# A change to a kernel

A Trainium2 kernel in raw Bass. Each change is traced through the code before it is run; then its result is given, and at the end why.

## The inputs

From the reference program:

~~~python
D_MODEL = 1024
BATCH = 1
SEQ = 256
DEPTH = 2
HEAD_DIM = 64
RWKV_DIM = 3 * D_MODEL // 8
CONV_DIM = D_MODEL // 4
ATTN_DIM = D_MODEL - RWKV_DIM - CONV_DIM
RWKV_HEADS = RWKV_DIM // HEAD_DIM
CONV_GROUPS = CONV_DIM // HEAD_DIM
ATTN_HEADS = ATTN_DIM // HEAD_DIM
DECAY_LORA = 32
ICLR_LORA = 32
VRES_LORA = 16
GATE_LORA = 64
RWKV_IN = 3 * RWKV_DIM + DECAY_LORA + ICLR_LORA + GATE_LORA
CONV_IN = 3 * CONV_DIM
ATTN_IN = 3 * ATTN_DIM
N_IN = RWKV_IN + CONV_IN + ATTN_IN
CONV_WIDTH = 3
DILATED_PATTERNS = ((128, 1), (512, 4), (2048, 16))
ATTN_BLOCK = 128
DIL_SPAN = ATTN_BLOCK * 16
ROPE_THETA = 10000.0
D_FF = 3584
N_EXPERTS = 8
TOP_K = 2
MOE_BLOCK = 128
N_DENSE = (DEPTH + 1) // 2
N_MOE = DEPTH // 2
NORM_EPS = 1e-6
GN_EPS = 64e-5
kernel_name = 'hybrid_rwkv7_shortconv_dilatedattn_moe'
~~~

The reference program's inputs, by name, type and shape:

~~~text
x: float32 [1, 256, 1024]
mix_norm: float32 [2, 1024]
w_in: float32 [2, 1024, 3200]
tshift_mu: float32 [2, 1280]
vres_w_in: float32 [1, 1024, 16]
vres_mu: float32 [1, 16]
vres_v0: float32 [1, 384]
vres_v2: float32 [1, 16, 384]
decay_w0: float32 [2, 384]
decay_w2: float32 [2, 32, 384]
iclr_a0: float32 [2, 384]
iclr_a2: float32 [2, 32, 384]
gate_g2: float32 [2, 64, 384]
k_k: float32 [2, 384]
k_a: float32 [2, 384]
r_k: float32 [2, 6, 64]
ln_x_w: float32 [2, 384]
ln_x_b: float32 [2, 384]
conv_w: float32 [2, 3, 256]
conv_out_norm: float32 [2, 4, 64]
q_norm: float32 [2, 64]
k_norm: float32 [2, 64]
attn_out_norm: float32 [2, 6, 64]
w_o: float32 [2, 1024, 1024]
ffn_norm: float32 [2, 1024]
dense_wg: float32 [1, 1024, 3584]
dense_wu: float32 [1, 1024, 3584]
dense_wd: float32 [1, 3584, 1024]
router: float32 [1, 1024, 8]
moe_wg: float32 [1, 8, 1024, 3584]
moe_wu: float32 [1, 8, 1024, 3584]
moe_wd: float32 [1, 8, 3584, 1024]
~~~

## The kernel

This version passes the check below. Parts that the changes do not touch are left out, as marked.

~~~python
from collections import namedtuple
from contextlib import ExitStack
import numpy as np
import concourse.bass as bass
from concourse import mybir
F32 = mybir.dt.float32
F32R = mybir.dt.float32r
I32 = mybir.dt.int32
U32 = mybir.dt.uint32
U8 = mybir.dt.uint8
ALU = mybir.AluOpType
ACT = mybir.ActivationFunctionType
AX = mybir.AxisListType
P = 128
D = 1024
T = 256
L = 2
KT = D // P
RW = 384
NRT = RW // P
HEADS = 6
HD = 64
# ... lines 23 to 25 left out
NE = 8
C = 64
NC = T // C
CW = 512
NJ = F // CW
# ... lines 31 to 34 left out
PIECE = HALF // 2
PIECES = 4
TAIL = N_IN // CW
TAIL_COLS = N_IN + VRES - TAIL * CW
NORM_EPS = 1e-6
GN_EPS = 64e-5
DECAY = float(np.exp(-0.5))
SEL_ROWS = 12
SEL_STEP = 32
SEL_GROUPS = (3, 2)
# ... lines 45 to 51 left out
N_CONST = _at
# ... lines 53 to 59 left out
N_PARAM = _at
SEATS = tuple({"A": P, "B": C}[kind] for kind in "BABABAAB")
FULL = SEATS.count(P)
# ... lines 63 to 75 left out
        at, n = CONST_COLS[name]
# ... lines 77 to 90 left out
    seen = np.zeros((T, T))
# ... lines 92 to 97 left out
    place, at = np.zeros(NE), {P: 0, C: FULL}
# ... lines 99 to 120 left out
def decoder_trunk(nc, x, consts, masks, params, lora, vres_v2, w_in, w_tail, w_o, dense_wg, dense_wu, dense_wd,
                  router, gains, moe_wg, moe_wu, moe_wd, out):
    with ExitStack() as ctx:
        def sem(name):
# ... lines 125 to 130 stand in the diff
        spare = ctx.enter_context(nc.sbuf_tensor("spare", [P, EXTRA], F32))
        flag = ctx.enter_context(nc.sbuf_tensor("flag", [P, 1], I32))
        order_id = ctx.enter_context(nc.sbuf_tensor("order_id", [P, NE], I32))
        to_row = [ctx.enter_context(nc.sbuf_tensor(f"to_row{n}", [P, 1], U32)) for n in range(2)]
        w_hi = ctx.enter_context(nc.sbuf_tensor("w_hi", [P, PIECES, PIECE], F32R))
        w_lo = ctx.enter_context(nc.sbuf_tensor("w_lo", [P, PIECES, PIECE], F32R))
        acts_hi = ctx.enter_context(nc.sbuf_tensor("acts_hi", [P, KT * T], F32R))
        acts_lo = ctx.enter_context(nc.sbuf_tensor("acts_lo", [P, KT * T], F32R))
        with nc.sbuf_tensor("da", [P, 8 * T], F32R) as da:
            da_hi, da_lo = da[:, 0:4 * T], da[:, 4 * T:8 * T]
        late = ctx.enter_context(nc.sbuf_tensor("late", [P, HALF], F32))
        psum = ctx.enter_context(nc.psum_tensor("bank", [P, 8, 512], F32))
        bank = [psum[:, b, :] for b in range(8)]
        h_hi, h_lo = (a[:, :].rearrange("p (k t) -> p k t", k=KT) for a in (acts_hi, acts_lo))
# ... lines 145 to 149 left out
            def take(self, n):
                a = self.at
                self.at += n
                assert self.at <= self.size, (self.at, self.size)
                return self.ap[:, a:a + n]
        keep = Region(arena[:, :], ARENA)
# ... lines 156 to 160 left out
        xT = keep.take(KT * T).rearrange("p (k t) -> p k t", k=KT)
        hT = keep.take(KT * T).rearrange("p (k t) -> p k t", k=KT)
        small = keep.take(320)
        rms, eps, gn_eps = small[:, 300:302], small[:, 302:303], small[:, 303:304]
# ... lines 165 to 168 left out
        pT = keep.take(22 * T).rearrange("p (k t) -> p k t", k=22)
        v_att = keep.take(2 * RW).rearrange("p (b n) -> p b n", b=2)
        v_first = keep.take(NRT * T).rearrange("p (i t) -> p i t", i=NRT)
# ... lines 172 to 177 stand in the diff
        inv_w, a_gate, tmp1, tmp2 = [g.rearrange("p (i t) -> p i t", i=NRT) for g in gram]
        g_gate = keep.take(NRT * T).rearrange("p (i t) -> p i t", i=NRT)
# ... lines 180 to 184 left out
        head_rn = keep.take(T)
# ... lines 186 to 243 left out
        pv_tok = small[:, 208:208 + 2 * VRES].rearrange("p (b n) -> p b n", b=2)
# ... lines 245 to 250 stand in the diff
            if j == NJ - 1:
                return acts_hi[:, 0:4 * T], acts_lo[:, 0:4 * T]
            return da_hi, da_lo
        def const(name, rows=P):
            at, n = CONST_COLS[name]
            return cst[0:rows, at:at + n]
        def param(l, name, i=0):
            at = l * N_PARAM + PARAM_COLS[name][0] + i
            return prm[:, at:at + 1]
        def spread(ap, n):
            return ap.rearrange("p (a m) -> p a m", a=1).to_broadcast([ap.shape[0], n, ap.shape[1]])
# ... lines 262 to 295 left out
        x_in = sem("x_in")
# ... lines 297 to 299 left out
        params_in = sem("params_in")
# ... lines 301 to 304 left out
        pc_free = sem("pc_free")
        x_turned = sem("x_turned")
        x_kept = sem("x_kept")
        x_left = sem("x_left")
        warm_set = sem("warm_set")
        sq_ready = sem("sq_ready")
# ... lines 311 to 317 stand in the diff
        conv_ready = sem("conv_ready")
# ... lines 319 to 325 left out
        rn_ready = sem("rn_ready")
        h_ready = sem("h_ready")
        unit_done = sem("unit_done")
        pv_kept = sem("pv_kept")
        unit_kept = sem("unit_kept")
# ... lines 331 to 396 left out
        wo_done = sem("wo_done")
# ... lines 398 to 403 stand in the diff
        da_low = sem("da_low")
        x_ffn = sem("x_ffn")
# ... lines 406 to 435 left out
        dn_done = sem("dn_done")
# ... lines 437 to 440 left out
        CHUNKS = (4, 5, 6, 2, 0, 1, 3)
# ... lines 442 to 455 left out
        SPLIT_IN = (4, 5, 2, 0, 1)
# ... lines 457 to 465 left out
        DENSE0 = 4 * len(SPLIT_IN) + KT
# ... lines 467 to 481 left out
        ORDER = [("g", 0), ("u", 0)]
# ... lines 483 to 501 left out
        slot_of, count_of, before = [], [], []
# ... lines 503 to 514 left out
        PER_E = len(EXPERT)
# ... lines 516 to 518 left out
        PIECES_E = 2 * PER_E
# ... lines 520 to 526 left out
        place_of = {key: i for i, key in enumerate(ORDER)}
# ... lines 528 to 546 left out
        def half_cols(slot):
# ... lines 548 to 554 stand in the diff
        TURN_BANKS = (2, 3, 4, 5)
# ... lines 556 to 638 left out
        def _(pool):
            pool_steps = [0]
            def then(ins):
                pool_steps[0] += 1
                ins.then_inc(pool_step, 1)
                pool.wait_ge(pool_step, pool_steps[0])
# ... lines 645 to 667 left out
            for l in range(L):
# ... lines 669 to 676 left out
                for n, mask in ((1, "strict"), (3, "incl")):
                    pool.tensor_tensor(by_six(gram[n]), by_six(gram[n]), spread(const(mask), 2 * HEADS),
                                       ALU.mult).then_inc(raw_masked, 1)
# ... lines 680 to 685 stand in the diff
                pool.indirect_dma_start(out, bass.IndirectOffsetOnAxis(index[:, :], 0), rows, None,
                                        compute_op=ALU.add).then_inc(rows_out, 16)
                pool.wait_ge(rows_out, 16 * (done + 1))
# ... lines 689 to 707 left out
        def _(pe):
# ... lines 709 to 724 left out
            def three(out_, a_hi, a_lo, b_hi, b_lo, first, final, **kw):
                pe.matmul(out_, a_hi, b_hi, start=first, stop=False, **kw)
                pe.matmul(out_, a_hi, b_lo, start=False, stop=False, **kw)
                return pe.matmul(out_, a_lo, b_hi, start=False, stop=final, **kw)
            def high_first(out_, weight_hi, weight_lo, hi, lo, low, first):
                if low:
                    pe.matmul(out_, weight_hi, lo, start=False, stop=False, skip_group_check=True)
                else:
                    pe.matmul(out_, weight_hi, hi, start=first, stop=False, skip_group_check=True)
                    pe.matmul(out_, weight_lo, hi, start=False, stop=False, skip_group_check=True)
# ... lines 735 to 747 stand in the diff
                pe.wait_ge(ms_ready, n + 1)
                for b in range(2):
                    last = mm(bank[SUM_BANKS[n]][:, T + b * P:T + (b + 1) * P], rms[:, b:b + 1].to_broadcast([P, P]), ident)
                last.then_inc(rn_ready, 1)
# ... lines 752 to 768 left out
            def head_spread(n, n_tiles, banks):
                pe.wait_ge(hs_root, n + 1)
                for t in by_group(n, n_tiles):
                    g = group_of(n, t)
                    at = (t // 2 if n % 2 else t % 2) * T
                    rows = slice(SEL_STEP * g, SEL_STEP * g + SEL_ROWS)
                    ins = mm(bank[banks[g]][:, at:at + T], selout[rows, t, :], head_rn[rows, :])
                    if last_of_group(n, t, n_tiles):
                        ins.then_inc(hs_bc, 1)
            def project(l, place, kind, n, first, final, u):
# ... lines 779 to 793 left out
                for k in range(KT):
# ... lines 795 to 800 stand in the diff
                                     k == 0, k == KT - 1)
                    elif kind == "cm":
                        c0 = n % 4 * P
                        last = mm(b[:, 0:T], w[:, c0:c0 + P], hT[:, k, :], k == 0, k == KT - 1)
                    else:
                        wide = P + VRES if l else P
# ... lines 807 to 812 stand in the diff
                        seen = max(bank_place(l, us0 + i)[2] for i in range(len(mine)))
                        if seen:
                            pe.wait_ge(unit_kept, UNIT0[l] + seen)
# ... lines 816 to 832 stand in the diff
                            o = bank[b][:, at:at + T]
# ... lines 834 to 844 stand in the diff
# ... lines 845 to 1121 left out
            def turn_output(l):
                pe.wait_ge(on_ready, l + 1)
                pe.wait_ge(o_ready, HEADS * l + HEADS)
                for i in range(NRT):
                    for b in range(2):
                        at = i % 2 * T + b * P
                        last = pe.transpose(bank[(4, 3)[i // 2]][:, at:at + P],
# ... lines 1129 to 1138 stand in the diff
                    pe.wait_ge(inputs_in, 16 * N_INPUTS)
                    lora_products(l, (("w", (4, 5)), ("a", (6, 7))))
                def lora_g():
                    pe.wait_ge(lora_kept, LORA0[l] + 1)
                    lora_products(l, (("g", (4, 5)),))
                def lora_v():
                    if l:
# ... lines 1146 to 1152 stand in the diff
                    if ch in TOGETHER:
# ... lines 1154 to 1176 left out
                for j in range(4):
# ... lines 1178 to 1182 left out
                    else:
# ... lines 1184 to 1208 stand in the diff
                                        if low:
                                            pe.wait_ge(h_low, KT + 1)
# ... lines 1211 to 1226 stand in the diff
                            last_ = three_w(bank[4 + dt // 2][:, dt % 2 * T:dt % 2 * T + T],
                                            w_hi[:, q, ws], w_lo[:, q, ws],
# ... lines 1229 to 1232 left out
                    def down(j, pieces=range(4)):
                        pe.wait_ge(da_low, j + 1)
                        for q in pieces:
                            pe.wait_ge(lo_ready, DENSE0 + 4 * place_of[("d", j)] + q + 1)
                            down_piece(j, q, range(KT)).then_inc(pc_free, 1)
                    def last_down():
                        down(NJ - 1, range(0, 2))
                        pe.wait_ge(lo_ready, DENSE0 + PIECES_E)
# ... lines 1241 to 1257 stand in the diff
                        if kind == "d" and j == NJ - 1:
# ... lines 1259 to 1455 left out
        def _(act):
            steps = [0]
            def then(ins):
                steps[0] += 1
                ins.then_inc(act_step, 1)
                act.wait_ge(act_step, steps[0])
            def copy(o, i, **kw):
# ... lines 1463 to 1469 stand in the diff
                    n = halves[("in", l, ch, q // 2)]
                    if q % 2 == 0:
                        act.wait_ge(ring_in[slot_of[n]], count_of[n])
                    act.wait_ge(pc_free, IN0[l, ch] + q + 1)
                    copy(w_hi[:, q, :], ring[:, slot_of[n], q % 2 * PIECE:(q % 2 + 1) * PIECE]).then_inc(hi_ready, 1)
            def split_out(l, i):
# ... lines 1476 to 1478 left out
                act.wait_ge(pc_free, WO0[l] + i + 1)
                copy(w_hi[:, i % 4, :], ring[:, slot_of[n], k % 2 * PIECE:(k % 2 + 1) * PIECE]).then_inc(hi_ready, 1)
            def keep_rows(hf):
                act.wait_ge(pe_turned, hf + 1)
                for b in range(2):
                    act.activation(hT[:, 4 * hf + 2 * b:4 * hf + 2 * b + 2, :].rearrange("p k t -> p (k t)"), bank[ROWS_BANKS[hf][b]][:, :], ACT.Square,
# ... lines 1485 to 1526 stand in the diff
                act.activation(head_rn[rows, :], head_rn[rows, :], ACT.Sqrt).then_inc(hs_root, 1)
            def keep_unit(l, kind, n):
# ... lines 1529 to 1535 left out
                else:
                    if l:
                        copy(pv_tok[:, n, :], b[:, P:P + VRES]).then_inc(pv_kept, 1)
                    ins = copy(v_att[:, n, 2 * P:3 * P], b[:, 0:P])
                ins.then_inc(unit_kept, 1)
            def keep_pair(l, ch, kind, n):
# ... lines 1542 to 1548 stand in the diff
                    src = bank[banks[i // 2]][:, i % 2 * T:i % 2 * T + T]
# ... lines 1550 to 1658 left out
            def dense_split(kind, j, pieces=range(4)):
                for q in pieces:
                    n = halves[(kind, 0, j, q // 2)]
                    if q % 2 == 0:
                        act.wait_ge(ring_in[slot_of[n]], count_of[n])
                    act.wait_ge(pc_free, DENSE0 + 4 * place_of[(kind, j)] + q + 1)
                    copy(w_hi[:, q, :], ring[:, slot_of[n], q % 2 * PIECE:(q % 2 + 1) * PIECE]).then_inc(
                        hi_ready, 1)
            def split(kind, j, seen, pieces=range(4)):
                for q in pieces:
# ... lines 1669 to 1672 left out
                    act.wait_ge(pc_free, seen.pieces + (MOE0 + c + 1))
                    raw = slot_tile(seen.slots[h])[:, c % 2 * PIECE:(c % 2 + 1) * PIECE]
                    copy(w_hi[:, q, :], raw).then_inc(hi_ready, 1)
# ... lines 1676 to 1692 stand in the diff
                act.activation(sq_qk, pT[:, 16:22, :], ACT.Square).then_inc(qk_sq, 1)
# ... lines 1694 to 1730 left out
                if l:
                    act.dma_start(gain_rows, gains).then_inc(gain_in, 16)
                    for hf in range(2):
                        keep_rows(hf)
# ... lines 1735 to 1760 stand in the diff
                        dense_high(j - 1)
                        dense_split("u", j)
# ... lines 1763 to 1877 left out
        def _(dve):
            steps = [0]
            def then(ins):
                steps[0] += 1
                ins.then_inc(dve_step, 1)
                dve.wait_ge(dve_step, steps[0])
# ... lines 1884 to 1886 left out
            def split_in(l, ch, pieces=range(4)):
                for q in pieces:
                    n = halves[("in", l, ch, q // 2)]
                    dve.wait_ge(hi_ready, IN0[l, ch] + q + 1)
                    TT(w_lo[:, q, :], ring[:, slot_of[n], q % 2 * PIECE:(q % 2 + 1) * PIECE],
                       w_hi[:, q, :].bitcast(F32), ALU.subtract).then_inc(lo_ready, 1)
            def split_out(l, i):
# ... lines 1894 to 1896 left out
                TT(w_lo[:, i % 4, :], ring[:, slot_of[n], k % 2 * PIECE:(k % 2 + 1) * PIECE],
                   w_hi[:, i % 4, :].bitcast(F32), ALU.subtract).then_inc(lo_ready, 1)
# ... lines 1899 to 1941 stand in the diff
                then(TS(t_[0:rows, :, 0:1], p_[0:rows, :, 0:1], -1.0, None, ALU.mult))
                then(TT(t_[0:rows, :, 1:T], p_[0:rows, :, 0:T - 1], p_[0:rows, :, 1:T], ALU.subtract))
                for i in range(n):
                    o = p_[0:rows, i, :] if o_ is None else o_
                    ins = STT(o, t_[0:rows, i, :], mu(i)[0:rows, :], p_[0:rows, i, :], ALU.mult, ALU.add)
                return ins
# ... lines 1948 to 1954 stand in the diff
                    return dve.copy_predicated(by_six(ap), spread(mask, 6), by_six(bank[b][:, 0:QUAD]))
# ... lines 1956 to 2107 left out
            def dense_split(kind, j, pieces=range(4)):
                for q in pieces:
                    n = halves[(kind, 0, j, q // 2)]
                    dve.wait_ge(hi_ready, DENSE0 + 4 * place_of[(kind, j)] + q + 1)
                    TT(w_lo[:, q, :], ring[:, slot_of[n], q % 2 * PIECE:(q % 2 + 1) * PIECE],
                       w_hi[:, q, :].bitcast(F32), ALU.subtract).then_inc(lo_ready, 1)
            def split(kind, j, seen, pieces=range(4)):
                for q in pieces:
                    c = 4 * place_of[(kind, j)] + q
                    dve.wait_ge(hi_ready, seen.pieces + (MOE0 + c + 1))
                    raw = slot_tile(seen.slots[c // 2])[:, c % 2 * PIECE:(c % 2 + 1) * PIECE]
# ... lines 2119 to 2142 stand in the diff
                for i in range(6):
                    last = STT(pT[:, 16 + i, :], pT[:, 16 + i, :], param(l, "q_g" if i < 3 else "k_g"),
# ... lines 2145 to 2147 left out
                dve.wait_ge(unit_kept, kept(l, "cm", 9))
# ... lines 2149 to 2218 left out
                for j in range(4):
                    if j < 3:
                        dve.wait_ge(wo_done, 3 * l + j + 1)
                    else:
                        dve.wait_ge(pc_free, PIECES + WO0[l] + KT)
                    two = xT[:, 2 * j:2 * j + 2, :]
                    TT(two, two, bank[WO_BANKS[j]][:, :].rearrange("p (k t) -> p k t", k=2), ALU.add).then_inc(
# ... lines 2226 to 2236 stand in the diff
                        for i in range(2):
                            cs = slice(i * 512, (i + 1) * 512)
                            last = TT(dense_act[:, cs], dense_sil[:, cs], bank[2 + i][:, :], ALU.mult)
                        last.then_inc(da_ready, 1)
                    def dense_low(j):
# ... lines 2242 to 2248 stand in the diff
                        if j > 1:
# ... lines 2250 to 2265 stand in the diff
                return ap.rearrange("p (b e) -> p b e", b=2)
            sel, logits, first, second, cand, gates = (cols(16 * n) for n in range(6))
# ... lines 2268 to 2523 left out
~~~

## The check

Each version is built for the chip and then run in the instruction-level simulator with its race detector on. The run must end, and the outputs must be finite and agree with the reference within bounds. A version can fail by a data race, a semaphore race, a deadlock, NaN or inf, wrong values, a read of memory that it has not written, or a refusal by the build. The simulator fills memory that was never written with NaN and refuses most reads of bytes that still belong to an earlier tile.

## Change 1, to the kernel above

~~~diff
--- before.py
+++ after.py
@@ -125,6 +125,10 @@
             return ctx.enter_context(nc.semaphore(name))
         ring = ctx.enter_context(nc.sbuf_tensor("ring", [P, SLOTS, HALF], F32))
         ARENA = 26220
+        RAW_AT = N_CONST + L * N_PARAM + L * RW + RW + KT * NE + 2 * KT * T + 320 + 22 * T + 2 * RW + NRT * T + NRT * NC * (C + 1)
+        with nc.sbuf_tensor("raw_pad", [P, RAW_AT], F32), nc.sbuf_tensor("raw_hi", [P, KT, T], F32R) as raw_hi, \
+                nc.sbuf_tensor("raw_lo", [P, KT, T], F32R) as raw_lo:
+            u_hi, u_lo = raw_hi[:, :, :], raw_lo[:, :, :]
         arena = ctx.enter_context(nc.sbuf_tensor("arena", [P, ARENA], F32))
         mask8 = ctx.enter_context(nc.sbuf_tensor("mask8", [P, 12 * C], U8))
         EXTRA = 3072
@@ -172,6 +176,7 @@
         w65 = keep.take(NRT * NC * (C + 1)).rearrange("p (i c t) -> p i c t", i=NRT, c=NC)
         QUAD = 2 * NRT * C
         ALL = 2 * QUAD
+        assert keep.at == RAW_AT
         grams = keep.take(4 * ALL)
         gram = [grams[:, n * ALL:(n + 1) * ALL] for n in (0, 2, 1, 3)]
         k_grams = grams[:, 2 * ALL:4 * ALL].rearrange("p (s e u x) -> p e u s x", s=2, e=2, u=2)
@@ -245,6 +250,8 @@
         dense = Region(arena[:, phase:ARENA], ARENA - phase)
         dense_sil = dense.take(4 * T)
         dense_act = dense.take(4 * T)
+        dense_z = dense.take(4 * T)
+        dense_rn = dense.take(T)
         assert dense.at <= 22 * T + 2 * RW
         mask_in = sq_qk.rearrange("p k t -> p (k t)")[:, 0:12 * C]
         def da_parts(j):
@@ -311,7 +318,6 @@
         ss_ready = sem("ss_ready")
         ms_ready = sem("ms_ready")
         rt_ready = sem("rt_ready")
-        eps_set = sem("eps_set")
         conv_squared = sem("conv_squared")
         conv_kept = sem("conv_kept")
         conv_root = sem("conv_root")
@@ -398,6 +404,10 @@
         wo_added = sem("wo_added")
         h_high = sem("h_high")
         h_low = sem("h_low")
+        u_high = sem("u_high")
+        u_low = sem("u_low")
+        z_done = sem("z_done")
+        sil_scaled = sem("sil_scaled")
         ds_done = sem("ds_done")
         da_ready = sem("da_ready")
         da_high = sem("da_high")
@@ -548,7 +558,9 @@
             return slot_tile(slot).rearrange("p (k c) -> p k c", k=KT // 2)
         def half_rows(slot):
             return slot_tile(slot).rearrange("p (i c) -> p i c", i=2)
-        SUM_BANKS = (7, 5, 3, 5)
+        SUM_BANKS = (7, 5, 7, 5)
+        RAW_CHUNKS = (4, 5)
+        DENSE_PLACE = (0, 6, 7, 3, 4, 5, 1, 2)
         WO_BANKS = (0, 1, 6, 7)
         TURN_AT = 2
         ROWS_BANKS = ((2, 3), (4, 0))
@@ -680,6 +692,11 @@
                 convolution(l)
                 pool.wait_ge(tt_done, 10 * l + 10)
                 pool.memset(y_cross[0:C, 0:RW], 0.0).then_inc(yc_zero, 1)
+                if l == 0:
+                    for j in range(NJ):
+                        pool.wait_ge(ds_done, j + 1)
+                        sil = dense_sil.rearrange("p (q t) -> p q t", q=4)
+                        pool.tensor_tensor(sil, sil, spread(dense_rn, 4), ALU.mult).then_inc(sil_scaled, 1)
             def add_rows(index, rows, seen, done):
                 pool.wait_ge(gate_ready, seen.pairs + 1)
                 pool.wait_ge(yg_kept, seen.outs + 2)
@@ -735,13 +752,11 @@
             def keep_awake(b, products):
                 for _ in range(products):
                     mm(bank[b][:, 0:T], ident, cst[:, 0:T])
-            def sum_squares(n, k, frees=0):
+            def sum_squares(n, k):
                 pe.wait_ge(sq_ready, KT * (n - 1) + k + 1)
                 for b in range(2):
                     last = pe.matmul(bank[SUM_BANKS[n]][:, b:b + 1], hT[:, k, b * P:(b + 1) * P], ones[:, 0:1],
                                      start=k == b == 0, stop=k == KT - 1, skip_group_check=True)
-                    if frees and b == 0:
-                        last.then_inc(pc_free, frees)
                 if k == KT - 1:
                     last.then_inc(ss_ready, 1)
             def spread_rms(n):
@@ -795,6 +810,8 @@
                     w = half_cols(slot_of[ns[k // 4]])[:, k % 4, :]
                     if first and ch in SPLIT_IN and k % 2 == 0:
                         pe.wait_ge(lo_ready, IN0[l, ch] + k // 2 + 1)
+                    if kind == "vb" and k == n == 0:
+                        pe.wait_ge(h_ready, KT * (l + 1))
                     if ch in SPLIT_IN:
                         ws = slice(k % 2 * CW + n % 4 * P, k % 2 * CW + (n % 4 + 1) * P)
                         last = three(b[:, 0:T], w_hi[:, k // 2, ws], w_lo[:, k // 2, ws], h_hi[:, k, :], h_lo[:, k, :],
@@ -807,6 +824,7 @@
                         last = mm(b[:, 0:wide], hT[:, k, n * P:(n + 1) * P], w[:, 0:wide], k == 0, k == KT - 1)
                 last.then_inc(unit_done, 1)
             def project_together(l, ch, mine, us0, hooks):
+                hi, lo = (u_hi, u_lo) if ch in RAW_CHUNKS else (h_hi, h_lo)
                 for q in range(PIECES):
                     pe.wait_ge(lo_ready, IN0[l, ch] + q + 1)
                     if q == 0:
@@ -816,17 +834,19 @@
                     for i in range(2):
                         k = 2 * q + i
                         if ch == CHUNKS[0] and k == 0:
-                            pe.wait_ge(h_high, KT * 2 * l + 1)
+                            pe.wait_ge(u_high, KT * l + 1)
                             for low in range(2):
                                 if low:
-                                    pe.wait_ge(h_low, KT * 2 * l + 1)
+                                    pe.wait_ge(u_low, KT * l + 1)
                                 for m, (kind, n) in enumerate(mine):
                                     b, at, _ = bank_place(l, us0 + m)
                                     high_first(bank[b][:, at:at + T], w_hi[:, q, n % 4 * P:(n % 4 + 1) * P],
-                                               w_lo[:, q, n % 4 * P:(n % 4 + 1) * P], h_hi[:, k, :], h_lo[:, k, :],
+                                               w_lo[:, q, n % 4 * P:(n % 4 + 1) * P], hi[:, k, :], lo[:, k, :],
                                                low, m % 2 == 0)
                             continue
                         if ch == CHUNKS[0]:
+                            pe.wait_ge(u_low, KT * l + k + 1)
+                        if ch == 2:
                             pe.wait_ge(h_low, KT * 2 * l + k + 1)
                         for m, (kind, n) in enumerate(mine):
                             b, at, _ = bank_place(l, us0 + m)
@@ -834,11 +854,11 @@
                             first, final = k == 0 and m % 2 == 0, k == KT - 1
                             if kind == "cm":
                                 ws = slice(i * CW + n % 4 * P, i * CW + (n % 4 + 1) * P)
-                                last = three(o, w_hi[:, q, ws], w_lo[:, q, ws], h_hi[:, k, :], h_lo[:, k, :],
+                                last = three(o, w_hi[:, q, ws], w_lo[:, q, ws], hi[:, k, :], lo[:, k, :],
                                              first, final, skip_group_check=True)
                             else:
                                 ws, hs = slice(i * CW + 2 * P, i * CW + 4 * P), slice(n * P, (n + 1) * P)
-                                last = three(o, h_hi[:, k, hs], h_lo[:, k, hs], w_hi[:, q, ws], w_lo[:, q, ws],
+                                last = three(o, hi[:, k, hs], lo[:, k, hs], w_hi[:, q, ws], w_lo[:, q, ws],
                                              first, final, skip_group_check=True)
                     last.then_inc(pc_free, 1)
                     if q in hooks:
@@ -1129,10 +1149,14 @@
                                             o_tok[:, b, 2 * i:2 * i + 2, :].rearrange("p h d -> p (h d)"), ident)
                 last.then_inc(ot_done, 1)
             for l in range(L):
-                if l == 0:
-                    spread_rms(0)
-                    keep_awake(6, 4)
                 us = units(l)
+                def sums_of_first():
+                    if l:
+                        pe.wait_ge(x_ffn, 4)
+                        for k in range(KT):
+                            sum_squares(2, k)
+                def spread_first():
+                    spread_rms(2 * l)
                 def lora_wa():
                     pe.wait_ge(hs_used, 2 * l + 1)
                     pe.wait_ge(lora_act, l + 1)
@@ -1146,7 +1170,8 @@
                         pe.wait_ge(lora_kept, LORA0[l] + 2)
                         pe.wait_ge(vres_shifted, l)
                         lora_products(l, (("v", (6, 7)),))
-                HOOKS = {2: {1: lambda: head_spread(2 * l, 6, (5, 6, 7))}, 0: {1: lora_wa, 2: lora_g, 3: lora_v}}
+                HOOKS = {4: {1: sums_of_first, 2: spread_first},
+                         2: {1: lambda: head_spread(2 * l, 6, (5, 6, 7))}, 0: {1: lora_wa, 2: lora_g, 3: lora_v}}
                 for u, unit in enumerate(us):
                     ch = CHUNKS[unit[0]]
                     at = unit[1:3]
@@ -1184,25 +1209,24 @@
                         last.then_inc(pc_free, 2)
                     if j and l:
                         turn_rows(j - 1)
-                    elif j:
-                        sum_squares(1, 2 * j - 2)
-                        sum_squares(1, 2 * j - 1)
+                    elif j >= 2:
+                        sum_squares(1, 2 * j - 4)
+                        sum_squares(1, 2 * j - 3)
                 if l:
                     turn_rows(3)
                     keep_awake(7, 5)
                 else:
-                    sum_squares(1, KT - 2)
-                    sum_squares(1, KT - 1)
-                    keep_awake(2, 1)
-                    spread_rms(1)
-                    keep_awake(2, 3)
+                    pe.wait_ge(wo_added, 2)
                     def columns(kind, j):
                         if j:
-                            pe.wait_ge(ds_done if kind == "g" else da_ready, j)
+                            pe.wait_ge(z_done if kind == "g" else da_ready, j)
+                        if kind == "u" and j == 0:
+                            pe.wait_ge(wo_added, 4)
                         for q in range(4):
                             pe.wait_ge(lo_ready, DENSE0 + 4 * place_of[(kind, j)] + q + 1)
                             for i in range(2):
                                 k = 2 * q + i
+                                at = DENSE_PLACE[k]
                                 if kind == "g" and j == k == 0:
                                     pe.wait_ge(h_high, KT + 1)
                                     for low in range(2):
@@ -1211,16 +1235,21 @@
                                         for t in range(4):
                                             ws = slice(t * P, (t + 1) * P)
                                             high_first(bank[t // 2][:, t % 2 * T:t % 2 * T + T], w_hi[:, q, ws],
-                                                       w_lo[:, q, ws], h_hi[:, k, :], h_lo[:, k, :], low, t % 2 == 0)
+                                                       w_lo[:, q, ws], h_hi[:, at, :], h_lo[:, at, :], low, t % 2 == 0)
                                     continue
                                 if kind == "g" and j == 0:
                                     pe.wait_ge(h_low, KT + k + 1)
                                 for t in range(4):
                                     ws = slice(i * CW + t * P, i * CW + (t + 1) * P)
                                     last_ = three_w(bank[(0 if kind == "g" else 2) + t // 2][:, t % 2 * T:t % 2 * T + T],
-                                                    w_hi[:, q, ws], w_lo[:, q, ws], h_hi[:, k, :], h_lo[:, k, :],
+                                                    w_hi[:, q, ws], w_lo[:, q, ws], h_hi[:, at, :], h_lo[:, at, :],
                                                     k == 0 and t % 2 == 0, k == KT - 1)
                             last_.then_inc(pc_free, 1)
+                            if kind == "g" and j == 0 and q == 1:
+                                for k in range(4, KT):
+                                    sum_squares(1, k)
+                            if kind == "g" and j == 0 and q == 2:
+                                spread_rms(1)
                     def down_piece(j, q, dts):
                         for dt in dts:
                             ws = slice(dt * P, (dt + 1) * P)
@@ -1241,17 +1270,9 @@
                         for r in range(4):
                             for q in range(2, 4):
                                 last_ = down_piece(NJ - 1, q, (2 * r, 2 * r + 1))
-                            last_.then_inc(dn_done, 1)
-                            if r >= 2:
-                                sum_squares(2, 2 * r - 4)
-                                sum_squares(2, 2 * r - 3)
-                        sum_squares(2, 4, 2)
-                        sum_squares(2, 5)
-                        sum_squares(2, 6)
-                        sum_squares(2, 7)
-                        keep_awake(1, 1)
-                        spread_rms(2)
-                        keep_awake(1, 2)
+                            if r < 3:
+                                last_.then_inc(dn_done, 1)
+                        last_.then_inc(pc_free, 2)
                     def three_w(*a):
                         return three(*a, skip_group_check=True)
                     for kind, j in ORDER:
@@ -1463,7 +1484,7 @@
                 return act.activation(o, i, ACT.Copy, **kw)
             def high_h(n, ks=range(KT)):
                 for k in ks:
-                    act.wait_ge(h_ready, KT * n + k + 1)
+                    act.wait_ge(h_ready, KT * (n // 2) + k + 1)
                     copy(h_hi[:, k, :], hT[:, k, :]).then_inc(h_high, 1)
             def split_in(l, ch, pieces=range(4)):
                 for q in pieces:
@@ -1485,42 +1506,39 @@
                                    accum_out=row_sums[:, 2 * hf + b:2 * hf + b + 1]).then_inc(row_squared, 1)
                 for b in range(2):
                     copy(x_tok[:, b, 512 * hf:512 * (hf + 1)], bank[ROWS_BANKS[hf][b]][:, :]).then_inc(act_turned, 1)
-            def norm(n, ready, between=None):
-                done, base, tiles = ready
-                if n == 2:
-                    between(range(0, 2))
-                if n == 1:
-                    between(range(0, 1))
-                for i in range(KT // tiles):
-                    act.wait_ge(done, base + i + 1)
-                    ks = slice(tiles * i, tiles * (i + 1))
-                    act.activation(hT[:, ks, :], xT[:, ks, :], ACT.Square).then_inc(sq_ready, tiles)
-                    if n == 1 and i == 0:
-                        between(range(1, 2))
+            def scaled_high(k, hi, at, gain, done):
+                act.activation(hi[:, at, :], xT[:, k, :], ACT.Identity, scale=gain).then_inc(done, 1)
+            def squares(i):
+                ks = slice(2 * i, 2 * i + 2)
+                act.activation(hT[:, ks, :], xT[:, ks, :], ACT.Square).then_inc(sq_ready, 2)
+            def root_of_sums(n):
                 act.wait_ge(ss_ready, n + 1)
                 act.activation(rms, bank[SUM_BANKS[n]][:, 0:2], ACT.Sqrt, bias=eps, scale=1.0 / D).then_inc(rt_ready, 1)
-                between(range(2, 3))
             def first_norm():
-                act.wait_ge(eps_set, 1)
+                act.wait_ge(warm_set, 2)
                 act.activation(root_of, eps, ACT.Sqrt)
                 scratch = hT.rearrange("p (b k) t -> p b (k t)", b=2)
-                act.wait_ge(x_in, 16)
+                def high_of_turned(i):
+                    act.wait_ge(x_turned, i + 1)
+                    for k in (2 * i, 2 * i + 1):
+                        act.activation(u_hi[:, k, :], bank[TURN_BANKS[i]][:, k % 2 * T:(k % 2 + 1) * T], ACT.Identity,
+                                       scale=param(0, "mix_norm", k)).then_inc(u_high, 1)
+                act.wait_ge(params_in, 16)
+                for i in range(2):
+                    high_of_turned(i)
+                split_in(0, 4, range(0, 1))
+                for i in range(2, 4):
+                    high_of_turned(i)
+                split_in(0, 4, range(1, 4))
                 for b in range(2):
                     last = act.activation(scratch[:, b, :], x_tok[:, b, :], ACT.Square, accum_out=x_sums[:, b:b + 1])
                 last.then_inc(ss_ready, 1)
                 act.wait_ge(ss_ready, 1)
                 act.activation(rms, x_sums, ACT.Sqrt, bias=eps, scale=1.0 / D).then_inc(rt_ready, 1)
-                split_in(0, 4, range(0, 1))
                 for i in range(2, 4):
-                    act.wait_ge(x_turned, i + 1)
+                    act.wait_ge(u_low, 2 * i + 2)
                     copy(xT[:, 2 * i:2 * i + 2, :].rearrange("p k t -> p (k t)"),
                          bank[TURN_BANKS[i]][:, :]).then_inc(x_left, 1)
-                high_h(0, range(0, 2))
-                split_in(0, 4, range(1, 2))
-                high_h(0, range(2, 4))
-                split_in(0, 4, range(2, 3))
-                high_h(0, range(4, 8))
-                split_in(0, 4, range(3, 4))
             def root(n):
                 act.wait_ge(hs_rec, n + 1)
                 rows = slice(0, SEL_STEP * SEL_GROUPS[n % 2])
@@ -1542,7 +1560,13 @@
                 act.wait_ge(pc_free, PIECES + IN0[l, ch] + PIECES)
                 b = bank[bank_place(l, [v[1:3] for v in units(l)].index((kind, n)))[0]][:, :]
                 b = b.rearrange("p (n t) -> p n t", n=2)
-                copy(pT[:, n:n + 2, :] if kind == "cm" else v_att[:, 0:2, 0:2 * P], b).then_inc(unit_kept, 2)
+                if kind == "cm":
+                    copy(pT[:, n:n + 2, :], b).then_inc(unit_kept, 2)
+                else:
+                    act.wait_ge(ms_ready, 2 * l + 1)
+                    for t in range(2):
+                        last = act.activation(v_att[:, t, 0:2 * P], b[:, t, :], ACT.Identity, scale=rms[:, t:t + 1])
+                    last.then_inc(unit_kept, 2)
             def keep_lora(l, n, o, banks, func, bias):
                 act.wait_ge(lora_done, LORA0[l] + (2, 2, 3, 4)[n])
                 for i in range(NRT):
@@ -1676,17 +1700,26 @@
             for l in range(L):
                 if l:
                     act.activation(root_of, eps, ACT.Sqrt)
-                    norm(2, (x_ffn, 0, 2), lambda pieces: split_in(1, 4, pieces))
-                    high_h(2, range(0, 3))
-                    split_in(1, 4, range(3, 4))
-                    high_h(2, range(3, KT))
+                    split_in(1, 4, range(0, 2))
+                    for i in range(4):
+                        act.wait_ge(x_ffn, i + 1)
+                        for k in (2 * i, 2 * i + 1):
+                            scaled_high(k, u_hi, k, param(1, "mix_norm", k), u_high)
+                        squares(i)
+                    split_in(1, 4, range(2, 4))
+                    split_in(1, 5, range(0, 2))
+                    root_of_sums(2)
+                    split_in(1, 5, range(2, 3))
                 else:
                     first_norm()
-                split_in(l, 5, range(0, 3))
+                    split_in(0, 5, range(0, 3))
                 keep_pair(l, 4, "cm", 16)
                 keep_pair(l, 4, "cm", 18)
                 split_in(l, 5, range(3, 4))
-                split_in(l, 2, range(0, 3))
+                high_h(2 * l, range(0, 4))
+                split_in(l, 2, range(0, 1))
+                high_h(2 * l, range(4, KT))
+                split_in(l, 2, range(1, 3))
                 keep_pair(l, 5, "cm", 20)
                 act.wait_ge(unit_kept, kept(l, "cm", 21))
                 act.wait_ge(mask_set, 1)
@@ -1735,26 +1768,29 @@
                     act.wait_ge(ss_ready, 4)
                     act.activation(rms, rms, ACT.Sqrt, bias=eps, scale=1.0 / D).then_inc(rt_ready, 1)
                 else:
-                    norm(1, (wo_added, 0, 2), lambda pieces: dense_split("g", 0, pieces))
-                if l == 0:
-                    high_h(1, range(0, 3))
-                    dense_split("g", 0, range(3, 4))
-                    high_h(1, range(3, KT))
-                if l == 0:
+                    dense_split("g", 0, range(0, 1))
+                    for i in range(4):
+                        act.wait_ge(wo_added, i + 1)
+                        for k in (2 * i, 2 * i + 1):
+                            scaled_high(k, h_hi, DENSE_PLACE[k], param(0, "ffn_norm", k), h_high)
+                        squares(i)
+                        if i == 0:
+                            dense_split("g", 0, range(1, 2))
+                    dense_split("g", 0, range(2, 4))
+                    dense_split("u", 0, range(0, 2))
+                    root_of_sums(1)
                     def dense_silu(j):
-                        act.wait_ge(pc_free, PIECES + DENSE0 + 4 * (place_of[("g", j)] + 1))
+                        act.wait_ge(z_done, j + 1)
                         if j:
                             act.wait_ge(da_ready, j)
-                        for i in range(2):
-                            last = act.activation(dense_sil[:, i * 512:(i + 1) * 512], bank[i][:, :], ACT.Silu)
-                        last.then_inc(ds_done, 1)
+                        act.activation(dense_sil, dense_z, ACT.Silu).then_inc(ds_done, 1)
                     def dense_high(j):
                         act.wait_ge(da_ready, j + 1)
                         if j:
                             last_user = ("d", j - 1) if j < NJ - 1 else ("u", j)
                             act.wait_ge(pc_free, PIECES + DENSE0 + 4 * (place_of[last_user] + 1))
                         copy(da_parts(j)[0], dense_act).then_inc(da_high, 1)
-                    dense_split("u", 0)
+                    dense_split("u", 0, range(2, 4))
                     dense_silu(0)
                     for j in range(1, NJ):
                         dense_split("g", j)
@@ -1899,43 +1935,72 @@
             def h_low_part(n, k):
                 dve.wait_ge(h_high, KT * n + k + 1)
                 TT(h_lo[:, k, :], hT[:, k, :], h_hi[:, k, :].bitcast(F32), ALU.subtract).then_inc(h_low, 1)
-            def norm(n, l, gain, between):
-                rn = bank[SUM_BANKS[n]][:, T:2 * T]
+            def scaled_low(k, hi, lo, at, gain, high, seen, done):
+                dve.wait_ge(high, seen + k + 1)
+                STT(lo[:, at, :], xT[:, k, :], gain, hi[:, at, :].bitcast(F32), ALU.mult, ALU.subtract).then_inc(done, 1)
+            def inverse_root(n):
                 dve.wait_ge(rt_ready, n + 1)
                 dve.reciprocal(rms, rms).then_inc(ms_ready, 1)
-                dve.wait_ge(rn_ready, n + 1)
-                for k in range(KT):
-                    STT(hT[:, k, :], xT[:, k, :], param(l, gain, k), rn, ALU.mult, ALU.mult).then_inc(h_ready, 1)
-                    if k:
-                        h_low_part(n, k - 1)
-                    if k in (2, 5):
-                        between(range(k // 3 + 2, k // 3 + 3))
-                h_low_part(n, KT - 1)
-                dve.wait_ge(h_ready, KT * (n + 1))
-            def first_norm():
-                def keep_x(i):
-                    dve.wait_ge(x_turned, i + 1)
+            def normal(l, ks):
+                for k in ks:
+                    STT(hT[:, k, :], xT[:, k, :], param(l, "mix_norm", k), bank[SUM_BANKS[2 * l]][:, T:2 * T], ALU.mult,
+                        ALU.mult).then_inc(h_ready, 1)
+            def head_bias(l):
+                rows = slice(0, SEL_STEP * SEL_GROUPS[0])
+                then(dve.reciprocal(head_rn[rows, :], bank[SUM_BANKS[2 * l]][rows, T:2 * T]))
+                then(STT(head_rn[rows, :], head_rn[rows, :], NORM_EPS, head_rn[rows, :], ALU.mult, ALU.mult))
+            def low_h(l, ks):
+                for k in ks:
+                    h_low_part(2 * l, k)
+            def first_parts():
+                def low_of_turned(i):
+                    dve.wait_ge(u_high, 2 * i + 2)
+                    for k in (2 * i, 2 * i + 1):
+                        STT(u_lo[:, k, :], bank[TURN_BANKS[i]][:, k % 2 * T:(k % 2 + 1) * T], param(0, "mix_norm", k),
+                            u_hi[:, k, :].bitcast(F32), ALU.mult, ALU.subtract).then_inc(u_low, 1)
+                for i in range(2):
+                    low_of_turned(i)
+                split_in(0, 4, range(0, 1))
+                for i in range(2, 4):
+                    low_of_turned(i)
+                split_in(0, 4, range(1, 4))
+                for i in range(2):
                     TS(xT[:, 2 * i:2 * i + 2, :].rearrange("p k t -> p (k t)"), bank[TURN_BANKS[i]][:, :], 1.0, None,
                        ALU.mult).then_inc(x_kept, 1)
-                keep_x(0)
-                dve.wait_ge(rt_ready, 1)
-                dve.reciprocal(rms, rms).then_inc(ms_ready, 1)
-                keep_x(1)
-                split_in(0, 4, range(0, 1))
+                inverse_root(0)
+                dve.wait_ge(x_left, 2)
+                dve.wait_ge(x_kept, 2)
+                split_in(0, 5, range(0, 2))
                 dve.wait_ge(rn_ready, 1)
-                dve.wait_ge(x_kept, 2)
-                for k in range(KT):
-                    if k == 4:
-                        dve.wait_ge(x_left, 2)
-                    STT(hT[:, k, :], xT[:, k, :], param(0, "mix_norm", k), bank[SUM_BANKS[0]][:, T:2 * T], ALU.mult,
-                        ALU.mult).then_inc(h_ready, 1)
-                    if k:
-                        h_low_part(0, k - 1)
-                    if k in (2, 6):
-                        split_in(0, 4, range(k // 4 + 1, k // 4 + 2))
-                h_low_part(0, KT - 1)
-                split_in(0, 4, range(3, 4))
-                dve.wait_ge(h_ready, KT)
+                normal(0, range(KT))
+                head_bias(0)
+                split_in(0, 5, range(2, 4))
+                low_h(0, range(0, 4))
+            def second_parts():
+                for i in range(4):
+                    if i < 3:
+                        dve.wait_ge(dn_done, i + 1)
+                    else:
+                        dve.wait_ge(pc_free, PIECES + DENSE0 + 4 * 3 * NJ)
+                    TT(xT[:, 2 * i:2 * i + 2, :], xT[:, 2 * i:2 * i + 2, :],
+                       bank[4 + i][:, :].rearrange("p (k t) -> p k t", k=2), ALU.add).then_inc(x_ffn, 1)
+                    if i == 0:
+                        continue
+                    dve.wait_ge(x_ffn, i)
+                    for k in (2 * i - 2, 2 * i - 1):
+                        scaled_low(k, u_hi, u_lo, k, param(1, "mix_norm", k), u_high, KT, u_low)
+                dve.wait_ge(x_ffn, 4)
+                for k in (KT - 2, KT - 1):
+                    scaled_low(k, u_hi, u_lo, k, param(1, "mix_norm", k), u_high, KT, u_low)
+                split_in(1, 4, range(2, 4))
+                split_in(1, 5, range(0, 2))
+                inverse_root(2)
+                split_in(1, 5, range(2, 3))
+                dve.wait_ge(rn_ready, 3)
+                normal(1, range(KT))
+                head_bias(1)
+                split_in(1, 5, range(3, 4))
+                low_h(1, range(0, 4))
             def shift(l, p_, mu, t_, o_=None, rows=P):
                 n = p_.shape[1]
                 t_ = t_[:, 0:n, :]
@@ -1948,7 +2013,10 @@
             def head_factor(n, b, first, second, ops):
                 dve.wait_ge(hs_sum, sum(SEL_GROUPS) * (n // 2) + SEL_GROUPS[0] + n % 2 * SEL_GROUPS[1])
                 rows = slice(0, SEL_STEP * SEL_GROUPS[n % 2])
-                then(TS(head_rn[rows, :], bank[b][rows, 0:T], first, second, *ops))
+                if n % 2:
+                    then(TS(head_rn[rows, :], bank[b][rows, 0:T], first, second, *ops))
+                else:
+                    then(STT(head_rn[rows, :], bank[b][rows, 0:T], first, head_rn[rows, :], *ops))
                 dve.reciprocal(head_rn[rows, :], head_rn[rows, :]).then_inc(hs_rec, 1)
             def recurrence(l):
                 def copied(ap, mask, b):
@@ -2119,24 +2187,26 @@
                     TT(w_lo[:, q, :], raw, w_hi[:, q, :].bitcast(F32), ALU.subtract).then_inc(lo_ready, 1)
             dve.memset(spare[:, 0:T], 0.0).then_inc(warm_set, 1)
             dve.memset(gn_eps, GN_EPS)
-            dve.memset(eps, NORM_EPS).then_inc(eps_set, 1)
+            dve.memset(eps, NORM_EPS).then_inc(warm_set, 1)
             dve.wait_ge(params_in, 16)
             for l in range(L):
                 if l:
-                    norm(2, l, "mix_norm", lambda pieces: split_in(1, 4, pieces))
+                    second_parts()
                 else:
-                    first_norm()
+                    first_parts()
                 rT, kT, vT = pT[:, 0:3, :], pT[:, 3:6, :], pT[:, 6:9, :]
                 if l:
                     gain0 = N_PARAM * l + PARAM_COLS["ffn_norm"][0]
                     TT(router_w, router_w, stretch(prm[:, gain0:gain0 + KT], NE), ALU.mult).then_inc(router_set, 1)
-                split_in(l, 5)
+                split_in(l, 2, range(0, 1))
+                low_h(l, range(4, KT))
+                dve.wait_ge(h_ready, KT * (l + 1))
                 if l == 0:
                     dve.wait_ge(inputs_in, 16 * N_INPUTS)
                     dve.tensor_copy(mask8[:, :], mask_in).then_inc(mask_set, 1)
                     dve.wait_ge(consts_in, 16)
-                split_in(l, 2, range(0, 3))
-                head_factor(2 * l, 4, 1.0 / HD, NORM_EPS, (ALU.mult, ALU.add))
+                split_in(l, 2, range(1, 3))
+                head_factor(2 * l, 4, 1.0 / HD, None, (ALU.mult, ALU.add))
                 split_in(l, 2, range(3, 4))
                 split_in(l, 0, range(0, 1))
                 dve.wait_ge(hs_bc, sum(SEL_GROUPS) * l + SEL_GROUPS[0])
@@ -2226,11 +2296,31 @@
                         wo_added, 1)
                     if l == 0 and j in (0, 2):
                         dense_split("g", 0, range(j // 2, j // 2 + 1))
+                    if l == 0 and j:
+                        dve.wait_ge(wo_added, j)
+                        for k in (2 * j - 2, 2 * j - 1):
+                            scaled_low(k, h_hi, h_lo, DENSE_PLACE[k], param(0, "ffn_norm", k), h_high, KT, h_low)
                 dve.wait_ge(wo_added, 4 * l + 4)
                 if l == 0:
-                    norm(1, 0, "ffn_norm", lambda pieces: dense_split("g", 0, pieces))
+                    for k in (KT - 2, KT - 1):
+                        scaled_low(k, h_hi, h_lo, DENSE_PLACE[k], param(0, "ffn_norm", k), h_high, KT, h_low)
+                    dense_split("g", 0, range(2, 4))
+                    dense_split("u", 0, range(0, 2))
+                    inverse_root(1)
+                    dense_split("u", 0, range(2, 3))
+                    dve.wait_ge(rn_ready, 2)
+                    then(TS(dense_rn, bank[SUM_BANKS[1]][:, T:2 * T], 1.0, None, ALU.mult))
+                    def dense_scale(j):
+                        dve.wait_ge(pc_free, PIECES + DENSE0 + 4 * (place_of[("g", j)] + 1))
+                        if j:
+                            dve.wait_ge(ds_done, j)
+                        for i in range(2):
+                            cs = slice(i * 512, (i + 1) * 512)
+                            last = TT(dense_z[:, cs].rearrange("p (q t) -> p q t", q=2),
+                                      bank[i][:, :].rearrange("p (q t) -> p q t", q=2), spread(dense_rn, 2), ALU.mult)
+                        last.then_inc(z_done, 1)
                     def dense_multiply(j):
-                        dve.wait_ge(ds_done, j + 1)
+                        dve.wait_ge(sil_scaled, j + 1)
                         dve.wait_ge(pc_free, PIECES + DENSE0 + 4 * (place_of[("u", j)] + 1))
                         if j:
                             dve.wait_ge(da_low, j)
@@ -2242,7 +2332,8 @@
                         dve.wait_ge(da_ready, j + 1)
                         dve.wait_ge(da_high, j + 1)
                         TT(da_parts(j)[1], dense_act, da_parts(j)[0].bitcast(F32), ALU.subtract).then_inc(da_low, 1)
-                    dense_split("u", 0)
+                    dense_split("u", 0, range(3, 4))
+                    dense_scale(0)
                     dense_split("g", 1)
                     dense_multiply(0)
                     for j in range(1, NJ):
@@ -2250,16 +2341,12 @@
                             dense_split("g", j)
                         dense_split("u", j)
                         dense_low(j - 1)
+                        dense_scale(j)
                         dense_split("d", j - 1)
                         dense_multiply(j)
                     dense_low(NJ - 1)
                     dense_split("d", NJ - 1)
                     split_in(1, 4, range(0, 2))
-                    for i in range(4):
-                        dve.wait_ge(dn_done, i + 1)
-                        TT(xT[:, 2 * i:2 * i + 2, :], xT[:, 2 * i:2 * i + 2, :],
-                           bank[4 + i][:, :].rearrange("p (k t) -> p k t", k=2), ALU.add).then_inc(x_ffn, 1)
-                    dve.wait_ge(x_ffn, 4)
             def cols(at, n=16):
                 return small[:, at:at + n]
             def per(ap):
~~~

### Trace

**Step 1. The hunks.**
- New `raw_hi` and `raw_lo`, opened behind the filler `raw_pad`, alias the arena from about `RAW_AT`; an assert ties it to `grams`.
- `dense_z` and `dense_rn` join the dense region.
- `eps_set` goes. `u_high`, `u_low`, `z_done`, `sil_scaled` come.
- `SUM_BANKS[2]` goes from 3 to 7. `RAW_CHUNKS`, `DENSE_PLACE` are new.
- Pool: seven scalings of `dense_sil` in layer 0.
- PE: chunks 4, 5 read `u`; hooks on chunk 4 make sums and spread; `vb` waits for `h_ready`; sums for norm 1 move; dense reads `at`; the down tail gives three `dn_done` and `pc_free` 2.
- ACT: unnormalised high parts, scaled `v`, later `high_h`, silu from `dense_z`.
- DVE: `scaled_low`, `head_bias`, `first_parts`, `second_parts`, `dense_scale`; `head_factor` adds `head_rn`.

**Step 2. Is the algebra the same?** With r the row factor, q = r·q'. The old head factor is mean(q²)+eps. The new one needs mean(q'²)+eps/r². `head_bias` takes the reciprocal of bank 7's spread r, then `STT(head_rn, NORM_EPS, head_rn, mult, mult)` gives eps/r². `head_factor` computes bank·1/64 + `head_rn`. This matches for q and k, tiles 16 to 21. `v` has tokens on partitions, so `scale=rms[:, t:t+1]` is right once `rms` holds the reciprocal; `ms_ready` 2l+1 is 1, then 3, and the increments are norms 0, 1, 2. For the FFN, z = r·g, silu(z)·r·u is correct.

**Step 3. Layer 0 start.** ACT waits `warm_set` 2; both memsets are DVE increments in one stream. The removed `x_in` wait is covered through `x_turned`. ACT reads bank 2 (`high_of_turned(0)`), and DVE waits `u_high` 2i+2 before reading the same bank: 2, 4, 6, 8. ACT's copy of banks 4 and 5 waits `u_low` 6 and 8, so no two engines read one bank together. DVE copies banks 2 and 3 after ACT has left them. `x_left` 2 and `x_kept` 2 are then waited before `split_in(0, 5)`, and that holds back PE's chunk 5. Chunk 4 may start at `u_high` 1, while banks 3 to 5 are still live; its `bank_place` is left out. In layer 1 chunk 4 similarly runs beside live banks 5 to 7, which fits only banks 0 to 4, but the printed lines do not settle it.

**Step 4. Does the hook deadlock in layer 0?** PE finishes q=2, increments `pc_free`, then `spread_rms(0)` needs `ms_ready` 1. DVE reaches `inverse_root(0)` after `split_in(0,4)` q=3, whose ACT half needs only the four precharged frees. `rt_ready` 1 follows the ACT squares. `rn_ready` then releases DVE. No cycle.

**Step 5. Layer 1 start.** The final down piece increments `pc_free` by 2, reaching PIECES+DENSE0+84, exactly what DVE's i=3 waits for; `dn_done` 1, 2, 3 serve the rest. ACT's `split_in(1,4)` q=0,1 needs the earlier two final down pieces, freed by `down(NJ-1, range(0,2))`. `u_high` 9 follows `x_ffn` 1; `u_low` 9 follows `x_ffn` 2. After q=1 PE waits `x_ffn` 4 before writing sums to bank 7, whose last reader was the fourth add. ACT supplies `sq_ready` 16 before its later splits. Root, then `inverse_root(2)`, need chunk-5 pieces 0 and 1, which need chunk-4 frees 0 and 1, already given. DVE's chunk-5 piece 2 needs chunk-4 q=2, whose free precedes the spread hook. Then `rn_ready` 3. It closes.

**Step 6. h parts.** `h_ready` is now 8 per layer; `high_h(2)` waits 8·1+k+1. `h_high` counts 8 (layer 0), 16 (dense), 24. `h_low_part(2,k)` waits 16+k+1, PE chunk 2 waits the same on `h_low`. ACT's order is high 0–3, split 2/q0, high 4–7, split q1–2; DVE's low and split order matches. `vb` waits all of `h_ready`.

**Step 7. Dense places.** `DENSE_PLACE` is a permutation: 0,6,7,3,4,5,1,2. Both writers and PE use it. Writes happen while wo still runs: after `wo_added` 1 places 0 and 6, after 4 places 1 and 2. The last two wo pieces are freed together after j=3, which fits places 1 and 2 being the inputs still live; the wo operand lines are left out.

**Step 8. Dense waits.** PE g0 writes banks 0 and 1 after `wo_added` 2, the adds which read those banks. Sums 0–3 occur inside wo, 4–7 after g0 q=1; the sum group stays alone in bank 5, so its written bits are not cleared by banks 0/1, as the Trainium skill's PSUM page bounds `first_mm` to a bank and quadrants. u0 q0,1 need g0 q0,1. Then the root, `ms_ready` 2, the spread after q=2. DVE's u0 q2 needs g0 q2's free, given before the spread. It closes.

**Step 9. Trips j=0, 3, 6.** `dense_scale(j)` waits g_j and `ds_done` j, so `dense_z` is not overwritten early. PE's next g waits `z_done` j. ACT waits `z_done` j+1 and `da_ready` j. Pool waits `ds_done` j+1; `dense_rn` was finished with `then` before `z_done`. The multiply waits `sil_scaled` j+1. All operands of the Pool instruction are in SBUF, as needed since GpSimd cannot reach PSUM.

**Step 10. Space and aliasing.** The dense region takes 13·256 = 3328 columns, below 6400. `u` takes 4096 columns: about the 3072 of `grams`, the 768 of `g_gate`, and about 256 beyond. What follows `g_gate` is in lines left out before `head_rn`. If nothing were taken there, `head_rn` would be the last tile of `u_lo`, and `head_bias` would overwrite it before chunk 5 reads it. Five lines are left out at that place, so this is open. The seat of `sq_qk`, which receives the masks early, is open too. Writers of `grams` and `g_gate` belong after the projections that read `u`, chunks 4 and 5; the square into `sq_qk` waits `kept(l,"cm",21)`, set only after chunk 5 ends.

**Step 11. Does `head_bias` race on bank 7?** It reads bank 7 after `h_ready` reaches 8, but before DVE makes chunk 5's last piece, so chunk 6 cannot run yet. `head_spread` into bank 7 waits `hs_root`, which follows `head_factor` on DVE. Chunk 6's bank is not printed.

**Step 12. Weighing.** No printed line breaks. The riskiest new access is the read of `u_lo` tile 7 beside `head_bias`, closed only by unprinted allocations. The forecast is a pass, with a race or wrong values as the residue.

Verdict before the run: it passes the check (chance of passing: 74 in 100).

### Result

The version passed the check. It also gave the right result on a Trainium2 chip.

## Why change 1 passed

A near version failed with a data race:

~~~text
PsumBankConflict: PSUM bank conflict (core 0): DVE READ(bank) and the earlier Activation READ(bank) both use PSUM bank 2, partitions 0-31, and nothing orders them: the earlier instruction is Activation instruction #3 and engine DVE is only synchronized with Activation instructions through #2.
Prior Instruction I-12847 : ACT Activation out=[dt.float32r@raw_hi_set+256:[[2048, 128], [1, 256]]] in=[dt.float32@bank_set+1280:[[4096, 128], [1, 256]], 0, dt.float32@arena_set+2699:[[26220, 128], [1, 1]], 0] func=ActivationFunctionType.Identity  update:S[u_high]++1
[cut]
~~~

From that version to this one:

~~~diff
--- before.py
+++ after.py
@@ -1537,4 +1537,5 @@
                 act.activation(rms, x_sums, ACT.Sqrt, bias=eps, scale=1.0 / D).then_inc(rt_ready, 1)
                 for i in range(2, 4):
+                    act.wait_ge(u_low, 2 * i + 2)
                     copy(xT[:, 2 * i:2 * i + 2, :].rearrange("p k t -> p (k t)"),
                          bank[TURN_BANKS[i]][:, :]).then_inc(x_left, 1)
@@ -1954,6 +1955,6 @@
             def first_parts():
                 def low_of_turned(i):
+                    dve.wait_ge(u_high, 2 * i + 2)
                     for k in (2 * i, 2 * i + 1):
-                        dve.wait_ge(u_high, k + 1)
                         STT(u_lo[:, k, :], bank[TURN_BANKS[i]][:, k % 2 * T:(k % 2 + 1) * T], param(0, "mix_norm", k),
                             u_hi[:, k, :].bitcast(F32), ALU.mult, ALU.subtract).then_inc(u_low, 1)
~~~

The weak place is the start of layer 0. ACT and DVE both read the turned `x` straight from PSUM. ACT's `high_of_turned(i)` reads two halves of `bank[TURN_BANKS[i]]`, and `low_of_turned(i)` reads the same halves. `dve.wait_ge(u_high, 2 * i + 2)` keeps DVE out until both ACT reads are done: 2, 4, 6, 8.

The near version waited `u_high` k+1. At k=0 that is 1, which covers the ACT read of the first half only. The message names ACT instruction #3, reading `bank_set+1280` (2·512+256, the second half of bank 2), with DVE synchronized through #2. Counting the `Sqrt` on `eps` as #1, k=0 is #2 and k=1 is #3.

The other added line, `act.wait_ge(u_low, 2 * i + 2)`, holds ACT's copies of banks 4 and 5 until `u_low` 6 and 8, after DVE's reads. The message does not show that pair; the same conflict is likely without it.

The deciding rule is in the message and in the Trainium skill's PSUM page: two engines may not use one bank and quadrant together, two reads and disjoint columns included.

The trace in hindsight. The forecast was right. Step 3 decided it: it lists the DVE waits "2, 4, 6, 8" and the ACT waits "`u_low` 6 and 8", and both recount correctly. One detail of step 3 is false and harmless: PE's chunk 4 also waits `lo_ready` for its first piece, which DVE makes only after `u_high` 4, and bank 2 is then still live as well, since DVE's `TS` copies banks 2 and 3 into `xT` later. 

Step 12 ranks the `u_lo` tile 7 overlap as riskiest; the near run instead shows the bank read pair, which step 3 had closed.

Steps 3, 7, 10 and 11 rested on left-out lines: `bank_place`, the wo operands, the takes before `head_rn`, and chunk 6's bank. Step 10's "belong after the projections" is a guess. The check settles these doubts in the simulator; the right result on the chip is separate evidence.

To carry over. When a change makes two engines read the same PSUM bank directly, check that each wait covers the other engine's last read of the whole bank, not just of the columns needed next.
